# Two transformer blocks: pooling, memory and windowed attention, gated recurrence, feed-forward

A Trainium2 kernel in raw Bass, and a series of changes to it. Each change is traced through the code, then its result is given.

`build_plan` records one ordered list of steps, and every engine program walks that list and issues the instructions that belong to its step kinds. The sync engine streams weights through four raw slots, the tensor engine accumulates GEMM groups in PSUM banks 0 to 3, uses banks 4 and 5 for transposes and banks 6 and 7 for attention, pooling and recurrence work. The scalar and vector engines evacuate and normalise, and gpsimd computes the reciprocal roots of the norms. SBUF buffers sit at fixed offsets and many share bytes, such as `qt` with `square` and `gate` with `q2` and `k2`. Semaphores order the engines, with counts that `tick` and `now` fix while the plan is built.

## The inputs

The reference program's inputs, by name, type and shape:

~~~text
x: float32 [1, 256, 1024]
mem: float32 [1, 256, 1024]
norm_mix: float32 [2, 1024]
w_in: float32 [2, 1024, 1024]
pool_w: float32 [1, 4, 192, 192]
pool_scale: float32 [1, 768]
kv_norm: float32 [1024]
w_kv: float32 [1024, 512]
k_norm: float32 [64]
q_norm: float32 [1, 64]
sinks: float32 [1, 12]
mem_norm: float32 [2, 1024]
w_mem_kv: float32 [2, 1024, 512]
mem_q_norm: float32 [2, 64]
mem_k_norm: float32 [2, 64]
w_out: float32 [2, 1024, 1024]
norm_mlp: float32 [2, 1024]
w_up: float32 [2, 1024, 4096]
w_down: float32 [2, 4096, 1024]
attn_norm_g_2: float32 [1, 1024]
w_in_2: float32 [1, 1024, 9216]
hg_lb_gamma_2: float32 [2, 1024]
hg_out_norm_g_2: float32 [1, 128]
q_norm_g_2: float32 [1, 128]
k_norm_g_2: float32 [1, 128]
rel_bias_table_2: float32 [32, 8]
w_branch_hg_2: float32 [1, 1024, 1024]
w_branch_attn_2: float32 [1, 1024, 1024]
w_out_2: float32 [1, 1024, 1024]
ffn_norm_g_2: float32 [1, 1024]
w_ffn_gate_2: float32 [1, 1024, 2816]
w_ffn_up_2: float32 [1, 1024, 2816]
w_ffn_down_2: float32 [1, 2816, 1024]
~~~

## The kernel

This version passes the check below. Parts that the changes do not touch are left out, as marked.

~~~python
from contextlib import ExitStack
import numpy as np
import concourse.bass as bass
from concourse import mybir
F32 = mybir.dt.float32
F32R = mybir.dt.float32r
BF16 = mybir.dt.bfloat16
I32 = mybir.dt.int32
ALU = mybir.AluOpType
ACT = mybir.ActivationFunctionType
AX_X = mybir.AxisListType.X
P = 128
SEQ = 256
TILES = SEQ // P
D = 1024
DCH = D // P
EPS = 1e-6
NEG = -1.0e30
UNIT_K = 4
NCOL = 512
UNIT = UNIT_K * NCOL
RAW_SLOTS, PART_SLOTS = 4, 3
HI_AHEAD = (PART_SLOTS - 1) * UNIT_K
AT_CHUNKS = 32
DH = 64
SWA_HEADS, KV_HEADS, MEM_HEADS = 12, 4, 4
WINDOWS = (2, 4, 8, 16)
PG = 192
D_FF, D_FF2 = 4096, 2816
H2 = 8
BUCKETS = 32
LEVELS = (1, 2, 4, 8, 16, 32, 64)
GAIN_ROWS = {}
# ... lines 34 to 39 left out
N_GAINS = _at
GEMMS = {
# ... lines 42 to 52 left out
def h_slot(c):
    return 8 + c % (AT_CHUNKS - 8)
class Plan:
    def __init__(self):
        self.steps, self.units, self.groups, self.batches = [], [], [], []
        self.count = {}
        self.group_of = {}
        self.hs_last = {}
        self.prob_batch = {}
        self.closed = {}
    def tick(self, name):
        self.count[name] = self.count.get(name, 0) + 1
        return self.count[name]
    def now(self, name):
        return self.count.get(name, 0)
    def add(self, kind, **st):
        st["kind"] = kind
        st["at"] = dict(self.count)
        self.steps.append(st)
        return st
    def mm(self, gemm, ng, kq, need=(), between=()):
        needs = need if isinstance(need, dict) else {0: need}
        kch, cols, base, how = GEMMS[gemm]
        g = self.group_of.get((gemm, ng))
        if g is None:
            n0 = ng * NCOL
            g = dict(gemm=gemm, ng=ng, n0=n0, w=min(NCOL, cols - n0), kch=kch, how=how, index=len(self.groups),
                     engine="dve" if how in ("res", "gate", "ffg", "ffu") else "act", chunks=0)
            g["free"] = {e: sum(o["engine"] == e for o in self.groups[:-1]) for e in ("act", "dve")}
            self.groups.append(g)
            self.group_of[gemm, ng] = g
        first = kq * UNIT_K
        u = dict(index=len(self.units), gemm=gemm, k0=first, kn=min(UNIT_K, kch - first), n0=g["n0"], w=g["w"],
                 c0=self.now("chunk"))
        self.units.append(u)
        g["last_unit"] = u["index"] + 1
        for k in range(u["kn"]):
            self.tick("chunk")
            self.add("mm", unit=u, group=g, k=k, need=list(needs.get(k, ())), start=g["chunks"] == 0,
                     stop=g["chunks"] == kch - 1)
            g["chunks"] += 1
            if k < len(between) and between[k]:
                between[k]()
    def evac(self, gemm, ng, **more):
        g = self.group_of[gemm, ng]
        self.add("evac", group=g, **more)
        g["done"] = self.tick("evac_" + g["engine"])
        return ("evac_" + g["engine"], g["done"])
    def batch(self, src, dst, how, need, gains=None, scale=None, head=None, more=()):
        b = dict(index=len(self.batches), src=src, dst=dst, how=how, need=need, gains=gains, scale=scale, head=head,
                 splits=[(dst, gains), *more])
        b["act"] = self.tick("t_act")
        b["dve"] = self.tick("t_dve") if how == "split" else self.now("t_dve")
        if len(self.batches) >= 2:
            o = self.batches[-2]
            b["free"] = ("t_dve", o["dve"]) if o["how"] == "split" else ("t_act", o["act"])
        self.batches.append(b)
        self.tick("t_full")
        self.add("batch", batch=b)
        return b
    def split_ready(self):
        return ("t_dve", self.now("t_dve"))
def build_plan():
    pl = Plan()
    def col_of(gain, c=0):
        return GAIN_ROWS[gain][0] + c
    def turn(src, c, dst, need, gain=None, one_gain=False, also=()):
        def cols(g):
            return None if g is None else (col_of(g),) * 2 if one_gain else (col_of(g, c), col_of(g, c + 1))
        return lambda: pl.batch([(src, c), (src, c + 1)], dst + c, "split", need, gains=cols(gain),
                                more=[(d + c, cols(g)) for d, g in also])
    def plain(src, c, dst, need, gain=None, scale=None, how="plain"):
        return lambda: pl.batch([(src, c), (src, c + 1)], dst, how, need, gains=(col_of(gain),) * 2 if gain else None,
                                scale=scale)
    def stats(name, src, need):
        pl.tick("stats")
        pl.add("stats", n=pl.now("stats"), src=src, name=name, need=need)
    def head_squares(src, heads, need, off=0):
        first, second, scale, normed = head_norm(src, heads, need, off)
        first()
        second()
        return scale, normed
    def head_norm(src, heads, need, off=0):
        st = dict(src=src, heads=heads, off=off, need=need)
        st["n"] = n = pl.tick("headnorm")
        squares = [lambda t=t: pl.add("head_squares", t=t, **st) for t in range(TILES)]
        return *squares, lambda: (pl.tick("head_scaled"), pl.add("head_scale", **st)), ("head_normed", n)
    def scores(kind, h, **more):
        hd = dict(a=pl.tick("head"), type=kind, h=h, use6=pl.tick("use6"), full6=pl.tick("full6"), **more)
        pl.add("scores", head=hd)
        return hd
    def turn_probs(hd):
        pl.add("normalise", head=hd)
        hd["batch"] = pl.batch(None, None, "probs", ("probs_ready", hd["a"]), head=hd)
        pl.prob_batch[hd["a"]] = hd["batch"]["index"] + 1
    def values(hd, chunk):
        close = hd["type"] == "moba" or hd["h"] % 2 == 1
        if hd["type"] == "moba" or not close:
            values.use7 = pl.tick("use7")
        pl.add("values", head=hd, batch=hd["batch"], use7=values.use7)
        pl.tick("values")
        return [lambda: take_values(hd, chunk, values.use7)] if close else []
    def take_values(hd, chunk, use7):
        pl.add("take_values", head=hd, chunk=chunk, hi7=pl.tick("hi7"))
        pl.closed[chunk] = ("free7", use7)
    def head_steps(heads):
        live, left = [], []
        for i in range(len(heads) + 4):
            def ahead(i=i):
                if i < len(heads):
                    live.append(scores(heads[i][0], heads[i][1], layer=heads[i][3]))
                if 2 <= i < len(heads) + 2:
                    turn_probs(live[i - 2])
                while left:
                    left.pop()()
            def behind(i=i):
                if i < len(heads):
                    pl.add("softmax", head=live[i])
                if 3 <= i < len(heads) + 3:
                    left.extend(values(live[i - 3], heads[i - 3][2]))
            yield ahead
            if i < len(heads) + 3:
                yield behind
    def woven_mm(order, steps):
        steps = list(steps)
        total = sum(min(UNIT_K, GEMMS[gm][0] - kq * UNIT_K) for gm, _, kq, *_ in order)
        at = 0
        def upto(n):
            nonlocal at
            while at < n and at < len(steps):
                steps[at]()
                at += 1
        seen = 0
        for gm, ng, kq, need, *after in order:
            kn = min(UNIT_K, GEMMS[gm][0] - kq * UNIT_K)
            pl.mm(gm, ng, kq, need() if callable(need) else need,
                  between=[lambda n=seen + k + 1: upto(n * len(steps) // total) for k in range(kn)])
            seen += kn
            for step in after:
                step()
        upto(len(steps))
    def halves(ready):
        return {0: [(ready[0], ready[1] - 1)], 2: [ready]}
    def pair(gemm, need, late=(), first_x=None):
        n = -(-GEMMS[gemm][0] // UNIT_K)
        ready = None
        for kq in range(n):
            pl.mm(gemm, 0, kq, need if kq == 0 else [ready] if ready else [],
                  between=[None] + list(late) if kq == 0 else ())
            if kq == 0 and late:
                ready = pl.split_ready()
            if kq == n - 1:
                done0 = pl.evac(gemm, 0)
                turns = first_x(done0) if first_x else []
            else:
                turns = []
            pl.mm(gemm, 1, kq, between=[None] + turns)
        return pl.split_ready(), pl.evac(gemm, 1)
    evens = (0, 2, 4, 6)
    AHEAD_1 = 7
    pl.add("gains", use6=pl.tick("use6"))
    pl.tick("full6")
    gains = ("free6", 1)
    for c in evens:
        turn("mem", c, 16, gains, "mem0")()
    first_mem = pl.split_ready()[1]
    need = {k: [("t_dve", first_mem - 3 + k // 2)] for k in (0, 2)}
    pl.mm("mem0", 0, 0, need, between=[turn("x", c, 0, gains, "mix0") for c in evens])
    r = pl.split_ready()
    stats("mem", "mem", ("mem_in", 16))
    pl.mm("mem0", 0, 1, between=[turn("mem", c, 24, gains, "mem1") for c in evens])
    kv_done = pl.evac("mem0", 0)
    stats("x0", "x", ("x_in", 16))
    scale_k, k_normed = head_squares("mkv0", 4, kv_done)
    pl.mm("in0", 1, 0, [r], between=[None, None, scale_k])
    pl.mm("in0", 1, 1, between=[plain("mkv0", 0, ("mkt0", 0), k_normed, "mk0")])
    hi_done = pl.evac("in0", 1)
    scale_q, q_normed = head_squares("nat", 4, hi_done, off=12)
    pl.mm("in0", 0, 0, between=[None, None, scale_q, plain("nat", 6, ("qt", 6), q_normed, "mq0")])
    pool_use = {}
    def pool_diff(gi):
        pl.tick("full6")
        pool_use[gi] = pl.tick("use6")
        pl.add("pool_diff", gi=gi, use6=pool_use[gi], need=("evac_act", pl.group_of["in0", 0]["done"]),
               full6=pl.now("full6"))
    def pool_mix(gi):
        pl.tick("full7")
        pl.tick("hi7")
        pl.add("pool_mix", gi=gi, use7=pl.tick("use7"), hi7=pl.now("hi7"), full7=pl.now("full7"), diff=pool_use[gi])
        return ("free7", pl.now("use7"))
    woven_mm([("in0", 0, 1, (), lambda: pl.evac("in0", 0)), ("mem1", 0, 0, ())],
             head_steps([("mem", h, 14 + h // 2, 0) for h in range(4)]))
    mixed = {}
    def pool_pair(gi):
        def go():
            pool_diff(gi)
            if gi:
                mixed[gi - 1] = pool_mix(gi - 1)
        return go
    pl.mm("mem1", 0, 1, between=[pool_pair(gi) for gi in range(4)])
    kv_done = pl.evac("mem1", 0)
    mixed[3] = pool_mix(3)
    scale_k, k_normed = head_squares("mkv1", 4, kv_done)
    pl.mm("out0", 0, 0, {0: [mixed[1]], 2: [mixed[2]], 3: [mixed[3]]},
          between=[None, None, scale_k, None])
    mix = mixed[3]
    def mlp(l, first, done1, gain, first_x):
        stats(gain, "x", done1)
        for half in (0, 1):
            up, down = f"up{l}{half}", f"down{l}{half}"
            def finish(ng):
                n = pl.tick("squares")
                pl.evac(up, ng, hs=n)
                return ng, n
            def turns(ng, n):
                def go(pr):
                    b = pl.batch([(("hs", (n - 1) % 2), pr), (("hs", (n - 1) % 2), pr + 1)],
                                 h_slot(half * 16 + ng * 4 + pr), "split", ("squared", n))
                    pl.hs_last[n] = b["index"] + 1
                return [lambda: go(0), None, lambda: go(2)]
            if half == 0:
                pl.mm(up, 0, 0, halves(first), between=[None, turn("x", 4, 0, done1, gain), turn("x", 6, 0, done1, gain)])
# ... lines 275 to 300 left out
        return first, done1
    def first_half(gain, dst=0, also=()):
        return lambda done0: [turn("x", c, dst, done0, gain, also=also) for c in (0, 2)]
    pl.mm("out0", 1, 0, between=[plain("mkv1", 0, ("mkt1", 0), k_normed, "mk1")])
    pl.mm("out0", 0, 1, [mix])
    done0 = pl.evac("out0", 0)
    pl.mm("out0", 1, 1, between=[None] + first_half("mlp0")(done0))
    first, done1 = pl.split_ready(), pl.evac("out0", 1)
    first, done1 = mlp(0, first, done1, "mlp0", first_half("kv", 16, [(0, "mix1")]))
    stats("mix1", "x", done1)
    pl.mm("kv", 0, 0, halves(first), between=[None] + [turn("x", c, 16, done1, "kv", also=[(0, "mix1")]) for c in (4, 6)])
    r = pl.split_ready()
    pl.mm("in1", 1, 0)
    pl.mm("kv", 0, 1, [r])
    kv_done = pl.evac("kv", 0)
    scale_k, k_normed = head_squares("kvn", 4, kv_done)
    dups = [plain("kdup", pr, ("kt1", pr), k_normed, "k") for pr in (0, 2)]
    pl.mm("in1", 1, 1, between=[None, None, scale_k])
    hi_done = pl.evac("in1", 1)
    scale_q, q_normed = head_squares("nat", 8, hi_done, off=8)
    pl.mm("in1", 0, 0, between=[dups[0], dups[1], None, scale_q])
    steps = list(head_steps([("mem", h, 14 + h // 2, 1) for h in range(4)] +
                            [("swa", h, 8 + h // 2, 1) for h in (8, 9, 10, 11, *range(8))]))
    low = []
    def low_norm():
        low.extend(head_norm("nat", 8, pl.evac("in1", 0), off=0))
    qs = [plain("nat", 6, ("qt", 6), q_normed, "mq1"), plain("nat", 4, ("qt", 4), q_normed, "q")]
    woven_mm([("in1", 0, 1, (), low_norm)], [qs[0], qs[1]] + steps[:AHEAD_1])
    between = {AHEAD_1 + 1: lambda: low[0](), AHEAD_1 + 3: lambda: low[1](), AHEAD_1 + 6: lambda: low[2](),
               AHEAD_1 + 8: lambda: plain("nat", 0, ("qt", 0), low[3], "q")(),
               AHEAD_1 + 9: lambda: plain("nat", 2, ("qt", 2), low[3], "q")()}
    for i in range(AHEAD_1, 24):
        if i in between:
            between[i]()
        steps[i]()
    woven_mm([("out1", 0, 1, {k: [pl.closed[12 + k]] for k in range(UNIT_K)}), ("out1", 1, 1, ())], steps[24:])
    mix = ("free7", pl.now("use7"))
    pl.mm("out1", 0, 0, [mix])
    done0 = pl.evac("out1", 0)
    pl.mm("out1", 1, 0, between=[None] + first_half("mlp1")(done0))
    first, done1 = pl.split_ready(), pl.evac("out1", 1)
    first, done1 = mlp(1, first, done1, "mlp1", first_half("attn2"))
    stats("attn2", "x", done1)
    pl.add("second_block")
    todo = []
    def run(n=1):
        while n and todo:
            step = todo.pop(0)
            if step:
                step()
                n -= 1
    uses = {}
    def level(l, j):
        k = 6 + pl.tick("levels") % 2
        use, full = pl.tick(f"use{k}"), pl.tick(f"full{k}")
        uses[l, j] = (k, use)
        if l == 1:
            scaled = [uses[0, 2 * j], uses[0, 2 * j + 1]]
        else:
            scaled = [uses[l - 1, j if l <= len(LEVELS) else j // 2]] if l else []
        pl.add("level", l=l, j=j, bank=k, use=use, full=full, scaled=scaled)
    def out_heads(q, t):
        k = 6 + t
        pl.tick(f"full{k}")
        pl.add("hg_out", q=q, t=t, bank=k, use=pl.tick(f"use{k}"), full=pl.now(f"full{k}"))
    def bias_rows():
        pl.tick("full6")
        pl.add("bias_rows", use6=pl.tick("use6"), full6=pl.now("full6"))
    def hg_norm():
        pl.add("hg_norm", n=pl.tick("headnorm"))
        pl.tick("head_scaled")
    def after_group(ng, need):
        nat2 = ("nat2", ng % 2)
        half, sec = ng % 2, ng // 2
        if sec == 0:
            todo.extend(plain(nat2, pr, ("q2", 4 * half + pr), need, scale=P ** -0.5) for pr in (0, 2))
        elif sec == 1:
            todo.extend(plain(nat2, pr, ("f2", 4 * half + pr), need, how="forget") for pr in (0, 2))
        elif sec == 2 and half:
            todo.append(bias_rows)
            for l in range(len(LEVELS) + 2):
                for j in range(2 if 1 <= l <= len(LEVELS) else 4):
                    todo.append(lambda l=l, j=j: level(l, j))
                    if 1 <= l <= len(LEVELS):
                        todo.append(lambda: None)
            todo.append(None)
            for q in (0, 1):
                for t in (0, 1):
                    todo.append(lambda q=q, t=t: out_heads(q, t))
            todo.append(hg_norm)
        elif sec in (3, 4):
            norm = dict(n=0)
            def squares():
                norm["n"] = pl.tick("headnorm")
                pl.add("head_squares2", n=norm["n"], slot=ng % 2, need=need)
            def scale():
                pl.tick("head_scaled")
                pl.add("head_scale2", n=norm["n"], slot=ng % 2)
            nm, g = ("aq", "q2") if sec == 3 else ("ak", "k2")
            todo[1:1] = [squares]
            todo[4:4] = [scale]
            todo[6:6] = [lambda pr=pr: plain(nat2, pr, (nm, 4 * half + pr), ("head_normed", norm["n"]), g)()
                         for pr in (0, 2)]
        elif sec == 6:
            todo.append(lambda: pl.add("hg_gate", slot=ng % 2, half=half, n=pl.tick("hg_gate"), need=need))
        if ng == 13:
            todo.append(lambda: pl.add("bias_tiles"))
            for i, step in enumerate(head_steps([("moba", h, 8 + h, 2) for h in range(H2)])):
                todo.extend([step, lambda: None] if i % 2 else [step])
    pl.mm("w2", 0, 0, halves(first), between=[None] + [turn("x", c, 0, done1, "attn2") for c in (4, 6)])
    r = pl.split_ready()
    pl.mm("w2", 1, 0)
    for ng in range(18):
        for kq in (0, 1):
            if ng > 1 or kq:
                pl.mm("w2", ng, kq, [r], between=[run] * UNIT_K)
        while ng == 14 and None in todo:
            step = todo.pop(0)
            if step:
                step()
        after_group(ng, pl.evac("w2", ng))
    while todo:
        run()
    hg_done = ("hg_gated", pl.now("hg_gate"))
    gates = [lambda g=g, h=h: pl.add("gates", branch=g, half=h, n=pl.tick("gates")) for g, h in ((1, 0), (1, 1), (0, 0), (0, 1))]
    turn_oh = [turn("oh", c, 0, hg_done, "hg", one_gain=True) for c in evens]
    closed = [{k: [pl.closed[8 + 4 * kq + k]] for k in range(UNIT_K)} for kq in (0, 1)]
    pl.mm("bat", 0, 0, closed[0], between=[turn_oh[0], gates[0], turn_oh[1]])
    pl.mm("bat", 0, 1, closed[1], between=[gates[1], turn_oh[2], None, turn_oh[3]])
    pl.evac("bat", 0)
    r = pl.split_ready()
    pl.mm("bat", 1, 0, between=[gates[2], None, gates[3]])
    pl.mm("bat", 1, 1)
    pl.evac("bat", 1)
    m_first, done1 = pair("bhg", [r], first_x=lambda done0: [turn("gate", c, 0, done0) for c in (0, 2)])
    first, done1 = pair("out2", halves(m_first), [turn("gate", c, 0, done1) for c in (4, 6)], first_x=first_half("ffn2"))
    stats("ffn2", "x", done1)
    def turns_g(ng, n, w, need):
        def go(pr):
            b = pl.batch([(("hs2", (n - 1) % 2), pr), (("hs2", (n - 1) % 2), pr + 1)], 8 + 4 * ng + pr, "split", need)
            pl.hs_last["g", n] = b["index"] + 1
        return [lambda: go(0), None, (lambda: go(2)) if w > 2 * P else None]
    last = None
    for ng in range(-(-D_FF2 // NCOL)):
        n = ng + 1
        if ng == 0:
            pl.mm("ffg", 0, 0, halves(first), between=[None] + [turn("x", c, 0, done1, "ffn2") for c in (4, 6)])
# ... lines 448 to 472 left out
    for st in pl.steps:
        if st["kind"] == "mm":
            c += 1
            for kind in ["split_hi"] * (min(len(chunks), c + min(HI_AHEAD, c + 1)) - hi):
                steps.append(dict(kind=kind, unit=chunks[hi][0], k=chunks[hi][1]))
                hi += 1
                while lo < hi - 1 or lo < hi == len(chunks):
                    steps.append(dict(kind="split_lo", unit=chunks[lo][0], k=chunks[lo][1]))
                    lo += 1
        steps.append(st)
    pl.steps = steps
    return pl
def two_blocks_kernel(nc, a, out, scratch):
    pl = build_plan()
    steps = pl.steps
    with ExitStack() as ctx:
        base = (nc.sbuf_base + 63) // 64 * 64
        room = nc.sbuf_usable_end - base - 64
        ctx.enter_context(nc.sbuf_tensor("whole_map", [P, room // 4], F32))
        def at(name, off, shape, dt=F32):
            return nc.alloc_sbuf_tensor_at(name, [P, *shape], dt, offset=base + off)
# ... lines 494 to 505 left out
        sink = at("sink_sb", o, [SWA_HEADS]); o += 64
        lb = at("lb", o, [2, H2]); o += 64
        arena = o
        sc = at("sc", o, [3, 512]); o += 3 * 512 * 4
        pt = at("pt", o, [2, 512]); o += 2 * 512 * 4
        mkv = [at(f"mkv{l}", o + 4096 * l, [TILES, 512]) for l in (0, 1)]; o += 8192
        mkt = [at(f"mkt{l}", o + 2048 * l, [2, SEQ]) for l in (0, 1)]; o += 4096
        nat = at("nat", o, [TILES, D])
        mem = at("mem_sb", o, [TILES, D])
        hs = at("hs", o, [2, TILES, NCOL]); o += 8192
        qt = at("qt", o, [8, SEQ])
        square = at("square", o, [D // 2])
        grows = at("grows", o + 4096, [P])
# ... lines 519 to 524 left out
        assert o <= room, (o, room)
        q2, k2 = at("q2", upper_hi, [H2, SEQ]), at("k2", upper_hi + 8192, [H2, SEQ])
        gate = at("gate", upper_hi, [2, TILES, D])
        f2, f2b = at("f2", upper_lo, [H2, SEQ]), at("f2b", upper_lo + 8192, [H2, SEQ // 2])
        attx = at("attx", upper_lo + 12288, [H2, P])
        oh, pt2 = at("oh", upper_lo, [TILES, D]), at("pt2", upper_lo + 8192, [2, 512])
        sgt = at("sgt", upper_lo + 12288, [TILES, 512])
        o = arena
        v2 = at("v2", o, [TILES, D]); ebias = at("ebias", o, [H2, SEQ]); sig2 = at("sig2", o, [TILES, NCOL]); o += 8192
        att = at("att", o, [H2, TILES, P]); sc2 = at("sc2", o, [3, 512]); o += 8192
        aq = at("aq", o, [H2, SEQ]); o += 8192
        ak = at("ak", o, [H2, SEQ])
        rrow, hot, tab = at("rrow", o, [384]), at("hot_sb", o + 1536, [384]), at("tab_sb", o + 3072, [H2]); o += 8192
        av = at("av", o, [TILES, D]); o += 8192
        nat2 = at("nat2", o, [2, TILES, NCOL]); hs2 = at("hs2", o, [2, TILES, NCOL]); o += 8192
        junk2 = at("junk2", o, [D], BF16); o += 2048
        lmask = at("lmask_sb", o, [len(LEVELS), P // 2]); o += len(LEVELS) * P * 2
        assert o <= room, (o, room)
        bank = [ctx.enter_context(nc.psum_tensor(f"bank{i}", [P, 512], F32)) for i in range(8)]
        S = {n: ctx.enter_context(nc.semaphore(n)) for n in (
# ... lines 545 to 549 left out
            "full6", "full7", "free6", "free7", "hi7",
            "squares_summed", "rstd_ready", "head_squares", "head_rstd", "head_normed",
            "bias_neg", "probs_raw", "probs_ready", "values_done",
            "lb_ready", "forget_ready", "squared", "sigmoid_ready", "hg_sig", "hg_gated", "gates_ready",
            "dve_chain", "act_chain", "pool_chain")}
        raw_in = [ctx.enter_context(nc.semaphore(f"raw_in{i}")) for i in range(RAW_SLOTS)]
        def wait(eng, need):
            eng.wait_ge(S[need[0]], need[1])
        SSQ, VAR, RSTD = 0, 16, 32
        HSS, HVAR, HR, HALF = 48, 80, 112, 144
        AM, AN, AL, AR, AE = 176, 182, 188, 194, 200
        def col(c, n=1):
            return stat[:, c:c + n]
# ... lines 563 to 565 left out
        def rstd_col(gemm):
            return RSTD + 2 * (norm_no[norm_of[gemm]] - 1)
# ... lines 568 to 577 left out
        def unit_ap(buf, slot, u):
            return buf[:, slot, 0:u["kn"] * u["w"]].rearrange("p (k n) -> p k n", k=u["kn"])
        def acc(g, t):
            return bank[2 * (g["index"] % 2) + t]
        def t_bank(b):
            return bank[4 + b["index"] % 2]
        natural = {"x": x, "mem": mem, "nat": nat, "oh": oh, "mkv0": mkv[0], "mkv1": mkv[1], "kvn": kvn}
        slotted = {"hs": hs, "nat2": nat2, "hs2": hs2}
        turned = {"qt": qt, "kt1": kt1, "mkt0": mkt[0], "mkt1": mkt[1], "q2": q2, "f2": f2, "aq": aq, "ak": ak}
        def chunk_of(src, t):
            name, c = src
            if name == "kdup":
                return kdup[:, t, c].rearrange("p two d -> p (two d)")
            if name == "gate":
                return gate[:, 0, t, c * P:(c + 1) * P]
            if isinstance(name, tuple):
                return slotted[name[0]][:, name[1], t, c * P:(c + 1) * P]
            return natural[name][:, t, c * P:(c + 1) * P]
        def segments(kind):
            return ((0, 0, 256), (1, 256, 256)) if kind == "mem" else ((0, 0, 128), (1, 128, 256))
        def prob_blocks(kind):
            if kind == "mem":
                return tuple((t * 256 + m * P, m, m * 256 + t * P, t) for m in (0, 1) for t in (0, 1))
            return ((0, 0, 0, 0), (128, 0, 128, 1), (256, 1, 256, 1))
        def scores_buf(hd):
            return (sc2 if hd["type"] == "moba" else sc)[:, (hd["a"] - 1) % 3]
        def pt_buf(hd):
            return (pt2 if hd["type"] == "moba" else pt)[:, (hd["a"] - 1) % 2]
        def pool_pieces(gi):
            cut = P if gi % 2 == 0 else P // 2
            for c0, c1 in ((0, cut), (cut, PG)):
                f = PG * gi + c0
                yield c0, c1, slice(f % P, f % P + c1 - c0), f // P
        def settle(eng, st):
            for name, count in (("t_full", "t_full"), ("full6", "full6"), ("full7", "full7"), ("values_done", "values"),
                                ("evac_dve", "evac_dve")):
                if st["at"].get(count):
                    eng.wait_ge(S[name], st["at"][count])
        last_level = {st["bank"]: st["use"] for st in steps if st["kind"] == "level"}
        block = ctx.enter_context(nc.Block())
        @block.sync
        def _(sp):
# ... lines 620 to 622 left out
            for st in steps:
                if st["kind"] == "split_hi" and st["k"] == 0:
                    u = st["unit"]
                    slot = u["index"] % RAW_SLOTS
                    if u["index"] >= RAW_SLOTS:
                        sp.wait_ge(S["w_lo_ready"], pl.units[u["index"] - RAW_SLOTS + 1]["c0"])
                    n0 = u["n0"] if u["gemm"] != "w2" else w2_order[u["n0"] // NCOL] * NCOL
                    src = weights[u["gemm"]][u["k0"] * P:(u["k0"] + u["kn"]) * P, n0:n0 + u["w"]]
                    sp.dma_start(unit_ap(raw, slot, u), src.rearrange("(k p) n -> p k n", p=P)).then_inc(raw_in[slot], 16)
                    if u["index"] == 0:
                        sp.dma_start(x[:], a["x"][0].rearrange("(t p) d -> p t d", p=P)).then_inc(S["x_in"], 16)
                elif st["kind"] == "store":
                    wait(sp, st["need"])
                    h = slice(st["half"] * NCOL, (st["half"] + 1) * NCOL)
                    sp.dma_start(out[0].rearrange("(t p) d -> p t d", p=P)[:, :, h], x[:, :, h]).then_inc(S["out_stored"], 16)
            sp.wait_ge(S["out_stored"], 32)
        @block.gpsimd
        def _(pool):
            chain = [0]
            def link(ins):
                ins.then_inc(S["pool_chain"], 1)
                chain[0] += 1
                pool.wait_ge(S["pool_chain"], chain[0])
            link(pool.memset(stat[:, HALF:HALF + 32], -0.5))
            for st in steps:
                kind = st["kind"]
                if kind == "stats":
                    c = 2 * (st["n"] - 1)
                    pool.wait_ge(S["squares_summed"], st["n"])
                    link(pool.tensor_scalar(col(VAR + c, 2), col(SSQ + c, 2), 1.0 / D, EPS, ALU.mult, ALU.add))
                    pool.tensor_tensor(col(RSTD + c, 2), col(VAR + c, 2), col(HALF, 2), ALU.pow
                                       ).then_inc(S["rstd_ready"], 1)
                    if st["name"] == "mlp0":
                        settle(pool, st)
                        pool.dma_start(dist[:], a["dist"]).then_inc(S["swa_in"], 16)
                elif kind in ("head_squares", "head_squares2", "hg_norm") and st.get("t") != 0:
                    cols = {"head_squares": TILES * st.get("heads", 0), "head_squares2": TILES * 4, "hg_norm": TILES * H2}[kind]
                    pool.wait_ge(S["head_squares"], st["n"])
                    link(pool.tensor_scalar(col(HVAR, cols), col(HSS, cols), 1.0 / (DH if kind == "head_squares" else P), EPS,
                                            ALU.mult, ALU.add))
                    pool.tensor_tensor(col(HR, cols), col(HVAR, cols), col(HALF, cols), ALU.pow
                                       ).then_inc(S["head_rstd"], 1)
                elif kind == "evac" and st["group"]["how"] == "relu":
                    h = hs[:, (st["hs"] - 1) % 2]
                    pool.wait_ge(S["evac_act"], st["group"]["done"])
                    pool.tensor_tensor(h, h, h, ALU.mult).then_inc(S["squared"], 1)
                elif kind == "second_block":
                    settle(pool, st)
                    pool.wait_ge(S["rstd_ready"], st["at"]["stats"])
                    link(pool.memset(tab[BUCKETS:BUCKETS + 1], NEG))
                    pool.dma_start(tab[0:BUCKETS], a["rel_bias_table_2"]).then_inc(S["block2_in"], 16)
                    pool.dma_start(hot[0:BUCKETS + 1], a["hot"]).then_inc(S["block2_in"], 16)
                    pool.dma_start(lmask[:], a["lmask"]).then_inc(S["block2_in"], 16)
                elif kind == "bias_rows":
                    pool.wait_ge(S["free6"], st["use6"])
                    pool.dma_start(scratch, rrow[0:H2, :]).then_inc(S["bias_out"], 16)
                elif kind == "bias_tiles":
                    settle(pool, st)
                    pool.wait_ge(S["bias_out"], 16)
                    src = bass.AP(tensor=scratch.tensor, offset=0, ap=[[1, P], [384, H2], [1, SEQ]])
                    pool.dma_start(ebias[:], src).then_inc(S["bias_in"], 16)
            pool.wait_ge(S["bias_out"], 16)
        @block.scalar
        def _(act):
            chain = [0]
            def tick(ins):
                ins.then_inc(S["act_chain"], 1)
                chain[0] += 1
            for st in steps:
# ... lines 692 to 705 left out
                elif kind == "stats":
# ... lines 707 to 720 left out
                    act.activation(junk[:], buf[:, 1, :], ACT.Square, accum_out=col(SSQ + 2 * (st["n"] - 1) + 1)
                                   ).then_inc(S["squares_summed"], 1)
                elif kind == "evac" and st["group"]["how"] in ("nat", "relu", "w2", "ffg"):
                    g = st["group"]
                    how, ng, w = g["how"], g["ng"], g["w"]
# ... lines 726 to 728 left out
                    func, done = ACT.Copy, "evac_act"
                    if how == "nat":
                        settle(act, st)
                        dst = {"mem0": mkv[0], "mem1": mkv[1], "kv": kvn}.get(g["gemm"])
                        if dst is None:
                            dst = nat[:, :, g["n0"]:g["n0"] + w]
                    elif how == "relu":
                        func = ACT.Relu
# ... lines 737 to 745 left out
                    else:
# ... lines 747 to 757 left out
                        else:
                            dst = nat2[:, ng % 2]
                        if st["at"].get("t_full"):
                            act.wait_ge(S["t_full"], st["at"]["t_full"])
                        if sec == 6:
# ... lines 763 to 766 left out
                elif kind == "batch":
# ... lines 768 to 770 left out
                    if how == "split":
                        for dst, gains in b["splits"]:
# ... lines 773 to 775 left out
                            for i in (0, 1):
                                ins = act.activation(at_hi[:, dst + i, :], tb[:, i * SEQ:(i + 1) * SEQ], ACT.Copy,
                                                     scale=gt[:, gains[i]:gains[i] + 1])
                    elif how == "plain":
                        nm, c = b["dst"]
                        if nm == "ak":
# ... lines 782 to 819 left out
                elif kind in ("head_squares2", "hg_norm"):
# ... lines 821 to 827 left out
                    for half in range(2 if kind == "hg_norm" else 1):
# ... lines 829 to 837 left out
                        if half == 0 and kind == "hg_norm":
                            tick(ins)
                            act.wait_ge(S["act_chain"], chain[0])
                    ins.then_inc(S["head_squares"], 1)
                    act.wait_ge(S["head_squares"], st["n"])
                elif kind == "hg_gate":
                    wait(act, st["need"])
# ... lines 845 to 853 left out
            def take_bank(k, use):
                if use > 1:
                    pe.wait_ge(S[f"free{k}"], use - 1)
# ... lines 857 to 999 left out
        def _(dve):
            chain = [0]
            def tick(ins):
                ins.then_inc(S["dve_chain"], 1)
                chain[0] += 1
            def link(ins):
                tick(ins)
                dve.wait_ge(S["dve_chain"], chain[0])
            for st in steps:
# ... lines 1009 to 1088 left out
                elif kind == "head_squares":
# ... lines 1090 to 1099 left out
                    if t == TILES - 1:
                        ins.then_inc(S["head_squares"], 1)
                    else:
                        link(ins)
# ... lines 1104 to 1193 left out
                elif kind == "bias_rows":
                    dve.wait_ge(S["full6"], st["full6"])
                    dve.tensor_copy(rrow[0:H2, :], bank[6][0:H2, 0:384]).then_inc(S["free6"], 1)
                elif kind == "level":
                    l = st["l"]
# ... lines 1199 to 1254 left out
def gain_rows(inputs):
    i = {k: np.asarray(v) for k, v in inputs.items()}
    rows = [i["norm_mix"], i["kv_norm"], i["mem_norm"], i["norm_mlp"], i["attn_norm_g_2"], i["ffn_norm_g_2"],
            i["hg_lb_gamma_2"], i["pool_scale"], i["hg_out_norm_g_2"], i["q_norm_g_2"], i["k_norm_g_2"]]
    for v in (i["k_norm"], i["q_norm"], i["mem_q_norm"][0], i["mem_q_norm"][1], i["mem_k_norm"][0], i["mem_k_norm"][1]):
        rows += [v, v]
    return np.concatenate([r.reshape(-1) for r in rows]).reshape(N_GAINS, P)
INPUTS = ["x", "mem", "w_in", "pool_w", "w_kv", "sinks", "w_mem_kv", "w_out", "w_up", "w_down", "w_in_2",
          "rel_bias_table_2", "w_branch_hg_2", "w_branch_attn_2", "w_out_2", "w_ffn_gate_2", "w_ffn_up_2",
          "w_ffn_down_2"]
def kernel(**inputs):
# ... lines 1266 to 1269 left out
    for name, v in [*((n, inputs[n]) for n in INPUTS), ("gains", gain_rows(inputs)), *shape_constants().items()]:
        v = np.ascontiguousarray(v)
        arrays[f"in_{name}"] = v
        aps[name] = nc.dram_tensor(f"in_{name}", v.shape, mybir.dt.from_np(v.dtype), kind="ExternalInput").ap()
    out = nc.dram_tensor("out_0", (1, SEQ, D), F32, kind="ExternalOutput").ap()
    scratch = nc.dram_tensor("bias_scratch", (H2, 384), F32, kind="Internal").ap()
# ... lines 1276 to 1278 left out
~~~

## The check

Each version is built for the chip and then run in the instruction-level simulator with its race detector on. The run must end, and the outputs must be finite and agree with the reference within bounds. A version can fail by a data race (a PSUM bank conflict among them), a semaphore race, a deadlock, NaN or inf, wrong values, a read of memory that it has not written, or a refusal by the build. The simulator fills memory that was never written with NaN and refuses most reads of bytes that still belong to an earlier tile.

## Change 1, to the kernel above

~~~diff
--- before.py
+++ after.py
@@ -655,7 +655,7 @@
                     if st["name"] == "mlp0":
                         settle(pool, st)
                         pool.dma_start(dist[:], a["dist"]).then_inc(S["swa_in"], 16)
-                elif kind in ("head_squares", "head_squares2", "hg_norm") and st.get("t") != 0:
+                elif kind in ("head_squares", "head_squares2", "hg_norm"):
                     cols = {"head_squares": TILES * st.get("heads", 0), "head_squares2": TILES * 4, "hg_norm": TILES * H2}[kind]
                     pool.wait_ge(S["head_squares"], st["n"])
                     link(pool.tensor_scalar(col(HVAR, cols), col(HSS, cols), 1.0 / (DH if kind == "head_squares" else P), EPS,
~~~

The change drops `st.get("t") != 0`, so the gpsimd branch that computes `HVAR` and `HR` runs on every `head_squares` step, including `t == 0`. Two things are to be checked: whether the count of `head_rstd` still matches the `n` of each norm, and whether each write of `HVAR` and `HR` is ordered against the engines that read the statistics.

`head_norm` ticks `headnorm` once and adds one `head_squares` step for each of the two tiles, both with the same `n`. gpsimd now enters the branch for both, and each pass ends in `.then_inc(S["head_rstd"], 1)`. After norm 1 the semaphore holds 2, the value that one increment per norm gives only after norm 2. This is a second fault; it touches later norms, while the order inside norm 1 breaks sooner.

The vector engine increments `head_squares` only at `t == TILES - 1`. The pass for `t` = 0 blocks until then, and the pass for `t` = 1 finds the count already there. `link` waits for each `tensor_scalar`, but the `pow` increments only `head_rstd`, on which gpsimd never waits. The second `tensor_scalar` therefore writes the eight `HVAR` columns with nothing ordering it behind the first `pow`, which reads them.

By the Trainium skill's GPSIMD page a core finishes its share before starting the next instruction, so this pair alone would not harm a chip; the race detector requires a semaphore.

Verdict: it fails with a data race.

Result: the version failed with a data race.

~~~text
RaceCondition: Single-core race (core 0)
WRITE(stat_57) without proper synchronization with prior op READ(stat_57) which is Pool instruction #12, but this WRITE is only synchronized with Pool instructions through #11.
Prior Instruction I-468 :  PL TensorTensor wait:S[pool_chain]>=4 out=[dt.float32@stat_57_set+112:[[248, 128], [1, 8]]] in=[dt.float32@stat_57_set+80:[[248, 128], [1, 8]], dt.float32@stat_57_set+144:[[248, 128], [1, 8]]] op=AluOpType.pow  update:S[head_rstd]++1
[cut]
~~~

## Change 2, to the kernel above

~~~diff
--- before.py
+++ after.py
@@ -383,7 +383,6 @@
                     todo.append(lambda l=l, j=j: level(l, j))
                     if 1 <= l <= len(LEVELS):
                         todo.append(lambda: None)
-            todo.append(None)
             for q in (0, 1):
                 for t in (0, 1):
                     todo.append(lambda q=q, t=t: out_heads(q, t))
@@ -405,8 +404,8 @@
             todo.append(lambda: pl.add("hg_gate", slot=ng % 2, half=half, n=pl.tick("hg_gate"), need=need))
         if ng == 13:
             todo.append(lambda: pl.add("bias_tiles"))
-            for i, step in enumerate(head_steps([("moba", h, 8 + h, 2) for h in range(H2)])):
-                todo.extend([step, lambda: None] if i % 2 else [step])
+            todo.append(None)
+            todo.extend(head_steps([("moba", h, 8 + h, 2) for h in range(H2)]))
     pl.mm("w2", 0, 0, halves(first), between=[None] + [turn("x", c, 0, done1, "attn2") for c in (4, 6)])
     r = pl.split_ready()
     pl.mm("w2", 1, 0)
~~~

The change moves the `None` marker in `todo` from before the `out_heads` steps to after `bias_tiles`, and queues the `moba` head steps without empty spacers. Two things are to be checked: whether every read of `q2` and `k2` is ordered before evacuations write the overlapping `gate`, and whether the closer-packed `moba` steps keep waits that cover `sc2`, `pt2` and banks 6 and 7.

`q2` and `k2` fill the 16 KiB at `upper_hi` that `gate` covers, and group 14 is the first past section 6. Group 5 queues 42 entries from `bias_rows` to `hg_norm`, and groups 6 to 9 insert four each, 58 in all. Each of these groups calls `run` eight times, and `run` pops a `None` without lowering `n`. Groups 6 to 12 take 56 and group 13 the rest, so all `level` and `out_heads` steps precede the evacuation of group 14. A `None` costs no run, so these steps keep the places and counts that they have in the kernel above. The moved marker is popped during group 14, behind `bias_tiles`, so the drain finds none.

A dropped spacer, `lambda: None`, adds no step. `head_steps` yields the same 23 steps in the same order, so `a`, `use6` and `use7` keep their values: three `sc2` slots, two `pt2` slots, and `take_bank` waiting for `use - 1`. Only `w2` matmuls and evacuations, in banks 0 to 3, and the weight splits placed in front of the matmuls move against them.

Verdict: it passes the check.

Result: the version passed the check.

## Change 3, on top of change 2

~~~diff
--- before.py
+++ after.py
@@ -328,7 +328,7 @@
     woven_mm([("in1", 0, 1, (), low_norm)], [qs[0], qs[1]] + steps[:AHEAD_1])
     between = {AHEAD_1 + 1: lambda: low[0](), AHEAD_1 + 3: lambda: low[1](), AHEAD_1 + 6: lambda: low[2](),
                AHEAD_1 + 8: lambda: plain("nat", 0, ("qt", 0), low[3], "q")(),
-               AHEAD_1 + 9: lambda: plain("nat", 2, ("qt", 2), low[3], "q")()}
+               15: lambda: plain("nat", 2, ("qt", 2), low[3], "q")()}
     for i in range(AHEAD_1, 24):
         if i in between:
             between[i]()
@@ -383,6 +383,7 @@
                     todo.append(lambda l=l, j=j: level(l, j))
                     if 1 <= l <= len(LEVELS):
                         todo.append(lambda: None)
+            todo.append(None)
             for q in (0, 1):
                 for t in (0, 1):
                     todo.append(lambda q=q, t=t: out_heads(q, t))
@@ -404,7 +405,6 @@
             todo.append(lambda: pl.add("hg_gate", slot=ng % 2, half=half, n=pl.tick("hg_gate"), need=need))
         if ng == 13:
             todo.append(lambda: pl.add("bias_tiles"))
-            todo.append(None)
             todo.extend(head_steps([("moba", h, 8 + h, 2) for h in range(H2)]))
     pl.mm("w2", 0, 0, halves(first), between=[None] + [turn("x", c, 0, done1, "attn2") for c in (4, 6)])
     r = pl.split_ready()
@@ -413,6 +413,7 @@
         for kq in (0, 1):
             if ng > 1 or kq:
                 pl.mm("w2", ng, kq, [r], between=[run] * UNIT_K)
+        if ng in (14,16,17): print("todo", ng, len(todo), None in todo)
         while ng == 14 and None in todo:
             step = todo.pop(0)
             if step:
~~~

The change keys the second low `qt` turn at 15, moves the `None` marker from after `bias_tiles` to before the `out_heads` steps, and prints the state of `todo`. Two things are to be checked: whether `between` still holds a turn for each `qt` chunk that the `swa` scores read, and whether steps queued behind `None` may run after `gate` evacuations begin overwriting `q2` and `k2`.

With `AHEAD_1 = 7` the entry `AHEAD_1 + 8` evaluates to 15, and the diff puts a literal 15 below it. One key holds one value and the later one stays, so the loop calls `plain("nat", 2, ("qt", 2), low[3], "q")` ahead of `steps[15]` and never turns `nat` 0. `swa` heads 0 to 3, two of `DH` = 64 per chunk, need `qt` chunks 0 and 1. Head 0 is entry 8, so its scores are `steps[16]`. The 2048 bytes of those chunks are also `square`, which starts at the same `o`, and no turn ever fills them as `qt`.

In front of the marker stand 53 queued entries, counting the inserts of groups 6 to 9. Groups 6 to 11 take 48, and group 12 pops the marker in its sixth `run`. The four `out_heads` and `hg_norm` follow in groups 12 and 13, before group 14 is evacuated. The `print` only reads `todo`. That place holds, and the read at `steps[16]` still meets bytes of `square`.

Verdict: it reads memory that it has not written, or goes out of bounds.

Result: the version read memory that it had not written, or went out of bounds.

~~~text
RuntimeError: Attempt to read data for sbuf tensor qt_69 (id: 27) accessed memory that's potentially conflicting with
  - square_70 (line 493, 
~~~

## Change 4, to the kernel above

~~~diff
--- before.py
+++ after.py
@@ -209,7 +209,7 @@
             pl.mm(gemm, 1, kq, between=[None] + turns)
         return pl.split_ready(), pl.evac(gemm, 1)
     evens = (0, 2, 4, 6)
-    AHEAD_1 = 7
+    AHEAD_1, SCALE_1 = 8, 3
     pl.add("gains", use6=pl.tick("use6"))
     pl.tick("full6")
     gains = ("free6", 1)
~~~

The change raises `AHEAD_1` from 7 to 8, which moves one head step into the `woven_mm` of `in1` and shifts the keys of `between`, and defines `SCALE_1`. Two things are to be checked: whether the turns into `qt` 0 and 2 still precede the `swa` scores that read them, and whether the waits of `settle` at the evacuation of `in1` group 0 can all be met.

`head_steps` puts the scores of entry i at step 2i, and `swa` head 0 is entry 8. The keys are now 9, 11, 14, 16 and 17, all distinct and inside `range(8, 24)`. Key 16 fills `qt` 0 and 1 ahead of `steps[16]`, the first scores that use them, and key 17 fills `qt` 2 and 3 ahead of `steps[24]`, `swa` head 4. `square` shares the bytes of `qt` 0 and 1, but its squares are taken at keys 9 and 11, and the turn needs `low[3]`, the end of that norm.

`steps[7]` now precedes `low_norm`; it holds the softmax of entry 3 and the `values` of entry 0. The evacuation's `at` therefore counts five `values`, four of them from layer 0. The fifth needs the probabilities turned in `steps[4]` and bank 7 after its six earlier uses, whose last release `out0` already awaited as `mix`. Both stand earlier in the list that every engine walks, so `settle` can be met. `SCALE_1` is a new name that no changed line reads.

Verdict: it passes the check.

Result: the version passed the check.
